# Rescheduling both Strassen-Winograd FFN passes: down-product order, early T/sum work, quadrant transposes, PSUM slot rotation, and the hooks that prepare the mixer

A Trainium2 kernel in Tile, reviewed for correctness before it was run.

## The reference

~~~python
import jax, jax.numpy as jnp
from jax import lax
import numpy as np
D_MODEL = 1024
BATCH = 1
SEQ = 1024
DEPTH = 1
N_HEADS = 8
HEAD_DIM = 64
ATTN_WIDTH = N_HEADS * HEAD_DIM
IDX_HEADS = 8
IDX_DIM = 64
TOPK_MAX = 256
Q_BLOCK = 128
POOL_WINDOWS = (2, 4, 8, 16)
POOL_GROUPS = len(POOL_WINDOWS)
POOL_GROUP_DIM = 128
POOL_WIDTH = POOL_GROUPS * POOL_GROUP_DIM
D_FF = 2816
ROPE_THETA = 10000.0
EPS = 1e-6
SPLITS = (ATTN_WIDTH, HEAD_DIM, HEAD_DIM, IDX_HEADS * IDX_DIM, IDX_DIM, IDX_HEADS,
          POOL_WIDTH, D_MODEL, D_MODEL)
D_IN = sum(SPLITS)
SPLIT_POINTS = [int(c) for c in np.cumsum(SPLITS)[:-1]]
kernel_name = "hybrid_dsa_pool_macaron_block"
def rms_norm(x, g):
    xf = x.astype(jnp.float32)
    y = xf * lax.rsqrt(jnp.mean(xf * xf, axis=-1, keepdims=True) + EPS)
    return (y * g.astype(jnp.float32)).astype(x.dtype)
def rope_tables(positions, dim):
    inv_freq = ROPE_THETA ** (-jnp.arange(0, dim, 2, dtype=jnp.float32) / dim)
    ang = positions.astype(jnp.float32)[..., None] * inv_freq
    return jnp.cos(ang), jnp.sin(ang)
def apply_rope(x, cos, sin):
    xf = x.astype(jnp.float32)
    half = xf.shape[-1] // 2
    x1, x2 = xf[..., :half], xf[..., half:]
    return jnp.concatenate([x1 * cos - x2 * sin, x2 * cos + x1 * sin], axis=-1).astype(x.dtype)
def swiglu(h, w1, w3, w2):
    return (jax.nn.silu(h @ w1) * (h @ w3)) @ w2
def dsa_attention(q, k, v, qi, ki, wi, topk):
    B, S = q.shape[0], q.shape[1]
    n_blocks = S // Q_BLOCK
    scale = HEAD_DIM ** -0.5
    idx_scale = (IDX_DIM ** -0.5) * (IDX_HEADS ** -0.5)
    key_pos = jnp.arange(S)
    gather = jax.vmap(lambda t, i: t[i])
    def block(bi):
        start = bi * Q_BLOCK
        qb = lax.dynamic_slice_in_dim(q, start, Q_BLOCK, axis=1)
        qib = lax.dynamic_slice_in_dim(qi, start, Q_BLOCK, axis=1)
        wib = lax.dynamic_slice_in_dim(wi, start, Q_BLOCK, axis=1)
        qpos = start + jnp.arange(Q_BLOCK)
        causal = key_pos[None, :] <= qpos[:, None]
        dots = jnp.einsum('bqhd,bsd->bqhs', qib, ki).astype(jnp.float32)
        score = jnp.einsum('bqhs,bqh->bqs', jax.nn.relu(dots), wib.astype(jnp.float32)) * idx_scale
        score = jnp.where(causal[None], score, -jnp.inf)
        _, sel = lax.top_k(score, topk)
        valid = sel <= qpos[None, :, None]
        ks = gather(k, sel)
        vs = gather(v, sel)
        logits = jnp.einsum('bqhd,bqkd->bqhk', qb, ks).astype(jnp.float32) * scale
        logits = jnp.where(valid[:, :, None, :], logits, -jnp.inf)
        p = jax.nn.softmax(logits, axis=-1).astype(v.dtype)
        return jnp.einsum('bqhk,bqkd->bqhd', p, vs)
    out = lax.map(block, jnp.arange(n_blocks))
    return out.transpose(1, 0, 2, 3, 4).reshape(B, S, N_HEADS * HEAD_DIM)
def multiscale_pool(u, w, b, scale):
    B, S = u.shape[0], u.shape[1]
    ug = u.reshape(B, S, POOL_GROUPS, POOL_GROUP_DIM)
    count_base = jnp.arange(1, S + 1, dtype=jnp.float32)[None, :, None]
    outs = []
    for g, win in enumerate(POOL_WINDOWS):
        xg = ug[:, :, g].astype(jnp.float32)
        c = jnp.cumsum(xg, axis=1)
        lag = jnp.pad(c[:, :-win], ((0, 0), (win, 0), (0, 0)))
        mean = (c - lag) / jnp.minimum(count_base, float(win))
        outs.append(mean - xg)
    pooled = jnp.stack(outs, axis=2).astype(u.dtype)
    mixed = jnp.einsum('bsgc,gcd->bsgd', pooled, w) + b
    return mixed.reshape(B, S, POOL_WIDTH) * scale
def setup_inputs(seed: int = 0) -> dict:
    key = jax.random.key(seed)
    ks = jax.random.split(key, 24)
    L = DEPTH
    f32 = jnp.float32
    def nrm(k, shape, fan_in):
        return jax.random.normal(k, shape, f32) * (fan_in ** -0.5)
    def gain(k, shape):
        return 1.0 + 0.02 * jax.random.normal(k, shape, f32)
    return {
        "x": jax.random.normal(ks[0], (BATCH, SEQ, D_MODEL), f32),
        "positions": jnp.broadcast_to(jnp.arange(SEQ, dtype=jnp.int32), (BATCH, SEQ)),
        "ffn1_norm": gain(ks[1], (L, D_MODEL)),
        "ffn1_w1": nrm(ks[2], (L, D_MODEL, D_FF), D_MODEL),
        "ffn1_w3": nrm(ks[3], (L, D_MODEL, D_FF), D_MODEL),
        "ffn1_w2": nrm(ks[4], (L, D_FF, D_MODEL), D_FF),
        "mix_norm": gain(ks[5], (L, D_MODEL)),
        "w_in": nrm(ks[6], (L, D_MODEL, D_IN), D_MODEL),
        "q_norm": gain(ks[7], (L, HEAD_DIM)),
        "k_norm": gain(ks[8], (L, HEAD_DIM)),
        "pool_w": nrm(ks[9], (L, POOL_GROUPS, POOL_GROUP_DIM, POOL_GROUP_DIM), POOL_GROUP_DIM),
        "pool_b": 0.02 * jax.random.normal(ks[10], (L, POOL_GROUPS, POOL_GROUP_DIM), f32),
        "pool_scale": gain(ks[11], (L, POOL_WIDTH)),
        "proj_attn": nrm(ks[12], (L, ATTN_WIDTH, D_MODEL), ATTN_WIDTH),
        "proj_pool": nrm(ks[13], (L, POOL_WIDTH, D_MODEL), POOL_WIDTH),
        "w_out": nrm(ks[14], (L, D_MODEL, D_MODEL), D_MODEL),
        "ffn2_norm": gain(ks[15], (L, D_MODEL)),
        "ffn2_w1": nrm(ks[16], (L, D_MODEL, D_FF), D_MODEL),
        "ffn2_w3": nrm(ks[17], (L, D_MODEL, D_FF), D_MODEL),
        "ffn2_w2": nrm(ks[18], (L, D_FF, D_MODEL), D_FF),
    }
def reference(x, positions, ffn1_norm, ffn1_w1, ffn1_w3, ffn1_w2, mix_norm, w_in, q_norm, k_norm,
              pool_w, pool_b, pool_scale, proj_attn, proj_pool, w_out,
              ffn2_norm, ffn2_w1, ffn2_w3, ffn2_w2):
    B, S = x.shape[0], x.shape[1]
    topk = min(TOPK_MAX, S // 4)
    cos, sin = rope_tables(positions, HEAD_DIM)
    cos_h, sin_h = cos[:, :, None, :], sin[:, :, None, :]
    for l in range(DEPTH):
        x = x + 0.5 * swiglu(rms_norm(x, ffn1_norm[l]), ffn1_w1[l], ffn1_w3[l], ffn1_w2[l])
        h = rms_norm(x, mix_norm[l])
        z = h @ w_in[l]
        q, k, v, qi, ki, wi, u, g_attn, g_pool = jnp.split(z, SPLIT_POINTS, axis=-1)
        q = apply_rope(rms_norm(q.reshape(B, S, N_HEADS, HEAD_DIM), q_norm[l]), cos_h, sin_h)
        k = apply_rope(rms_norm(k, k_norm[l]), cos, sin)
        qi = apply_rope(qi.reshape(B, S, IDX_HEADS, IDX_DIM), cos_h, sin_h)
        ki = apply_rope(ki, cos, sin)
        y_attn = dsa_attention(q, k, v, qi, ki, wi, topk)
        y_pool = multiscale_pool(u, pool_w[l], pool_b[l], pool_scale[l])
        merged = (jax.nn.sigmoid(g_attn) * (y_attn @ proj_attn[l])
                  + jax.nn.sigmoid(g_pool) * (y_pool @ proj_pool[l]))
        x = x + merged @ w_out[l]
        x = x + 0.5 * swiglu(rms_norm(x, ffn2_norm[l]), ffn2_w1[l], ffn2_w3[l], ffn2_w2[l])
    return x
_drawn_inputs = setup_inputs
def setup_inputs(seed=0):
    import zlib
    import numpy as np
    out = dict(_drawn_inputs(seed))
    spreads = {}
    factors = {'ffn1_norm': 5.604,
     'mix_norm': 4.856,
     'q_norm': 8.0,
     'k_norm': 8.0,
     'pool_b': 5.43,
     'pool_scale': 6.535,
     'ffn2_norm': 7.906}
    for name, (base, spread) in spreads.items():
        noise = np.random.default_rng([zlib.crc32(name.encode()), seed]).standard_normal(out[name].shape)
        drawn = base * np.exp(spread * noise) if base else spread * noise
        out[name] = __import__('jax').numpy.asarray(drawn.astype(out[name].dtype))
    for name, factor in factors.items():
        out[name] = (out[name] * factor).astype(out[name].dtype)
    return out
~~~

## The kernel before

This version passed the check below.

Parts that the change does not touch are left out, as marked.

~~~python
import concourse.bass as bass
import concourse.tile as tile
from concourse import mybir
from concourse.masks import make_identity
F32 = mybir.dt.float32
F32R = mybir.dt.float32r
I32 = mybir.dt.int32
F16 = mybir.dt.float16
AF = mybir.ActivationFunctionType
OP = mybir.AluOpType
AX = mybir.AxisListType
S = 1024
D = 1024
FF = 2816
NB = S // 128
ND = D // 128
NF = FF // 128
NPAIR = NF // 2
H = 8
HD = 64
TOPK = 256
C_Q, C_K, C_V, C_QI, C_KI, C_WI, C_U, C_GA, C_GP = 0, 512, 576, 640, 1152, 1216, 1224, 1736, 2760
WINDOWS = (2, 4, 8, 16)
EPS = 1e-6
IDX_SCALE = (64.0 ** -0.5) * (8.0 ** -0.5)
BIG = 1e30
ROUND = 12582912.0
NEWTON = 2.0 ** 26
LAGS = (6, 6, 5, 4, 4, 4, 4, 4)
LAG_V = 2
INV_FREQ = [1.0, 0.7498942017555237, 0.5623413324356079, 0.4216965138912201, 0.3162277638912201,
# ... lines 32 to 38 left out
TWO_PI_PIECES = []
# ... lines 40 to 48 left out
class Block:
    F_END = 71
    R_END = 136
    def __init__(self, tc, ins, out):
        self.tc, self.nc = tc, tc.nc
        self.i, self.out = ins, out
        self.pe_t = self.dv_t = 0.0
        self.bg = None
        self.paused = False
        self.nps = 0
        self.open = ()
    def cut(self, arena, end, kib, shape):
        n = 1
# ... lines 62 to 66 left out
        if len(shape) > 1:
            names = "abcd"[:len(shape)]
            ap = ap.rearrange(f"p ({' '.join(names)}) -> p {' '.join(names)}", **dict(zip(names, shape)))
        return ap
    def f(self, kib, *shape):
        return self.cut(self.fa, self.F_END, kib, shape)
    def r(self, kib, *shape):
        return self.cut(self.ra, self.R_END, kib, shape)
    def ps(self):
        while self.nps % 4 in self.open:
            self.nps += 1
        t = self.psum[:, self.nps % 4]
        self.nps += 1
        return t
    def mm(self, out, lhsT, rhs, start, stop):
        self.nc.tensor.matmul(out, rr(lhsT), rr(rhs), start=start, stop=stop)
        self.pe_t += max(108.0, rhs.free_size() * 0.4219)
    def tp(self, out, in_):
        self.nc.tensor.transpose(out, in_, self.ident)
        self.pe_t += 109.0
    def dve(self, n, fn, *a, **k):
        self.pump()
        self.dv_t = max(self.dv_t, self.pe_t) + 200.0 + 1.06 * n
        fn(*a, **k)
    def pump(self):
        while self.bg is not None and not self.paused and self.dv_t < self.pe_t:
            self.bg_step()
    def bg_step(self):
        c = next(self.bg, None)
        if c is None:
            self.bg = None
        else:
            self.dv_t += c
    def split(self, hi, lo, src, lo_on="dve", hi_on="act"):
        nc = self.nc
        if hi_on == "act":
            nc.scalar.copy(rr(hi), src)
        else:
            nc.gpsimd.tensor_scalar(rr(hi), src, 1.0, 1.0, op0=OP.mult, op1=OP.mult)
        if lo_on == "dve":
            self.dve(src.free_size(), nc.vector.tensor_tensor, rr(lo), src, hi, op=OP.subtract)
        else:
            nc.gpsimd.tensor_tensor(rr(lo), src, hi, op=OP.subtract)
    def rsqrt_guess(self, y, v, t):
        V = self.nc.vector
        V.tensor_scalar(t.bitcast(I32), v.bitcast(I32), 1, None, op0=OP.logical_shift_right)
        V.tensor_scalar(y.bitcast(I32), t.bitcast(I32), -1.0, float(0x5F3759DF - 2 ** 31), op0=OP.mult, op1=OP.add)
    def rsqrt(self, y, v, t):
        V = self.nc.vector
# ... lines 116 to 153 left out
    def rope_tables(self):
        nc = self.nc
        V = nc.vector
# ... lines 157 to 175 left out
        A = nc.scalar
# ... lines 177 to 183 left out
    def norm_stats(self, b, n):
        V = self.nc.vector
# ... lines 186 to 197 left out
        self.dv_t += 1800
    def norm_scale(self, b, gain, hnat):
        self.dve(1024, self.nc.vector.scalar_tensor_tensor, hnat, self.X[:, b], self.st[:, 8 + b:9 + b], gain, op0=OP.mult,
                 op1=OP.mult)
    def norm_back(self, b, hnat):
        nc = self.nc
        t = self.ps()
# ... lines 205 to 208 left out
        nc.scalar.copy(rr(hi), tt)
        self.dve(1024, nc.vector.tensor_tensor, rr(lo), tt, hi, op=OP.subtract)
    def gain_row(self, dst, src, queue):
        queue.dma_start(dst, src.to_broadcast([128, D]))
    def wide(self, z, whi, wlo, src, n, cols=((0, 512), (512, 1024))):
        zf = z.rearrange("p a n -> p (a n)")
        for c in range(n):
            for j, (w, s) in enumerate(((whi, 0), (whi, 1), (wlo, 0))):
                for a, b in cols:
                    self.mm(zf[:, a:b], w[:, c], src(s, c)[:, a:b], start=(c == 0 and j == 0),
                            stop=(c == n - 1 and j == 2))
    def h(self, s, c):
        return self.H[:, s, c]
    def down_part(self, y, b, acts, ws, start, stop):
        last = len(acts) - 1
        for k, (a, w) in enumerate(zip(acts, ws)):
            for j, (s, t) in enumerate(((0, 0), (0, 1), (1, 0))):
                for n in range(2):
                    self.mm(y[:, n], a[:, s, b * 128:(b + 1) * 128], w[:, t, n * 512:(n + 1) * 512],
                            start=(start and k == 0 and j == 0), stop=(stop and k == last and j == 2))
    def down_add(self, y, b, scale):
        x = self.X[:, b]
        self.dve(1024, self.nc.vector.scalar_tensor_tensor, x, y.rearrange("p a n -> p (a n)"), scale, x, op0=OP.mult,
                 op1=OP.add)
    def down(self, b, acts, ws, scale):
        y = self.ps()
        self.down_part(y, b, acts, ws, True, True)
        self.down_add(y, b, scale)
    A_OPS = ("A11", "S2", "A12", "S1", "S3", "S4", "A22")
    W_OPS = ("B11", "T2", "B21", "T1", "T3", "B22", "T4")
    CHAIN = "XYXYWYW"
    FIRST = ((2, 0), (3, 0), (2, 2), (3, 2), (2, 6), (3, 6), (2, 1), (2, 4), (2, 3), (2, 5), (3, 1), (3, 4), (3, 3), (3, 5))
    PLAIN = ((0, "B11"), (0, "B21"), (1, "B11"), (1, "B21"), (0, "B12"), (0, "B22"), (1, "B12"), (1, "B22"))
    def chain_mm(self, out, lhsT, rhs, start, stop):
        self.nc.tensor.matmul(out, rr(lhsT), rr(rhs), start=start, stop=stop, skip_group_check=True)
        self.pe_t += max(108.0, rhs.free_size() * 0.4219)
    def take_ops(self, where):
        self.A = [[self.r(o, 4, 512) for o in where["A"][n]] for n in self.A_OPS]
        self.ring = [self.r(o, 2, 4, 128) for o in where["ring"]]
        self.slots = [self.r(o, 2, 2, 512) for o in where["slots"]]
        self.plain = [self.r(o, 2, 4, 128) for o in where["plain"]]
    def op_back(self, j, q, t):
        hi, lo = (a[:, :, q * 128:(q + 1) * 128] for a in self.A[j])
        self.nc.scalar.copy(rr(hi), t)
        self.nc.vector.tensor_tensor(rr(lo), t, hi, op=OP.subtract)
    def quad_back(self, b):
        x = self.X[:, b]
        t = self.ps()
        tt = t.rearrange("p a (c n) -> p a c n", n=128)
        for k in range(2):
            for c in range(4):
                self.tp(tt[:, k, c], x[:, (4 * k + c) * 128:(4 * k + c + 1) * 128])
        for k, j in enumerate((0, 2) if b < 4 else (5, 6)):
            self.op_back(j, b % 4, tt[:, k])
        self.nc.scalar.copy(x, t.rearrange("p a n -> p (a n)"))
    def sums_of(self, q):
        V = self.nc.vector
        x0, x1 = self.X[:, q], self.X[:, q + 4]
        a11, a12, a21, a22 = x0[:, 0:512], x0[:, 512:], x1[:, 0:512], x1[:, 512:]
        V.tensor_tensor(a22, a21, a22, op=OP.add)
        V.tensor_tensor(a21, a11, a21, op=OP.subtract)
        V.tensor_tensor(a11, a22, a11, op=OP.subtract)
        V.tensor_tensor(a12, a12, a11, op=OP.subtract)
    def sum_op(self, n, q):
        x = self.X[:, q + (4 if n in ("S1", "S3") else 0)]
        k = 512 if n in ("S1", "S4") else 0
        self.op_back(self.A_OPS.index(n), q, x[:, k:k + 512].rearrange("p (c n) -> p c n", n=128))
    def ffn(self, w1, w3, w2, xsrc, where, begin, before, hooks_up, hooks_down, last):
        nc = self.nc
        A_, V = nc.scalar, nc.vector
        banks = self.psum.rearrange("p s a n -> p (s a) n")
        f = self.f
        self.take_ops(where)
        A, ring = self.A, self.ring
        raw = [f(47.5, 8, 256), f(55.5, 8, 256)]
        tt = [f(38, 4, 128), f(40, 4, 128)]
        p1 = [f(42, 512), f(44, 512)]
        s11 = f(2.5, 512)
        sq = dict(b12=f(28, 512), b21=f(63.5, 512), b22=f(26, 512))
        cq = dict(b12=f(30, 512), b21=f(66, 512), b22=f(24, 512))
        S = [f(6 + 2 * k, 512) for k in range(4)]
# ... lines 290 to 294 left out
        d_a, d_t = self.d_a, self.d_t
        nq = 2 * NPAIR
        seq = list(self.FIRST) + [(q, j) for q in range(4, nq) for j in range(7)]
        ng = len(seq)
        LOOK = 4
        def load13(q, a=0, b=256):
            if q < nq:
                nc.sync.dma_start(raw[q % 2][:, :, a:b], w13[q % 2][:, :, q // 2 * 256 + a:q // 2 * 256 + b])
        def load2(p):
            nc.sync.dma_start(raw2, w2v[:, 2 * p:2 * p + 2, :])
        def quads(q):
            x = raw[q % 2]
            return dict(B11=x[:, 0:4, 0:128], B12=x[:, 0:4, 128:256], B21=x[:, 4:8, 0:128], B22=x[:, 4:8, 128:256])
        def combine(q, names):
            B = quads(q)
            for n in names:
                o, x, y = {"T1": (tt[0], B["B12"], B["B11"]), "T2": (tt[1], B["B22"], tt[0]),
                           "T3": (B["B12"], B["B22"], B["B12"]), "T4": (B["B21"], B["B21"], tt[1])}[n]
                V.tensor_tensor(o, x, y, op=OP.subtract)
        after = {3: (2, "T1 T2 T4"), 4: (3, "T1 T2 T4"), 5: (2, "T1 T2 T3"), 9: (3, "T1 T2 T3"), 13: (4, "")}
        for g in range(14, ng):
            after[g] = (seq[g][0], {0: "T1 T2", 3: "T3", 5: "T4"}.get(seq[g][1], ""))
        def split(g, lo_on="dve"):
            if g >= ng:
                return
            q, j = seq[g]
            B = quads(q)
            src = {"T1": tt[0], "T2": tt[1], "T3": B["B12"], "T4": B["B21"]}.get(self.W_OPS[j])
            src = B[self.W_OPS[j]] if src is None else src
            s = ring[g % 6]
            A_.copy(rr(s[:, 0]), src)
            (V if lo_on == "dve" else nc.gpsimd).tensor_tensor(rr(s[:, 1]), src, s[:, 0], op=OP.subtract)
            if g in after:
                combine(after[g][0], after[g][1].split())
            if g == 9:
                load13(4)
            if g == 13:
                load13(5)
            if g > 13 and j == 6:
                load13(q + 2)
        def bank(q, which):
            if q < 4:
                return banks[:, {"X": 0, "V": 2, "Y": 4 + q % 2, "W": 5 + q % 2}[which] + q % 2]
            return banks[:, (3 * (q - 4) + "XYW".index(which)) % 8]
        def chain_of(q, j):
            return "V" if q < 4 and j == 6 else self.CHAIN[j]
        def block_product(z, s, a, start, cols=(0, 512)):
            m, n = cols
            for c in range(4):
                for k, (w, h) in enumerate(((0, 0), (0, 1), (1, 0))):
                    self.chain_mm(z[:, m:n], s[:, w, c], a[h][:, c, m:n], start=start and c == 0 and k == 0 and m == 0,
                                  stop=c == 3 and k == 2)
        def product(g):
            q, j = seq[g]
            block_product(bank(q, chain_of(q, j)), ring[g % 6], A[j], j in (0, 1, 4) or chain_of(q, j) == "V")
        def plain_split(i, lo_on="dve"):
            m, n = self.PLAIN[i]
            s, src = self.plain[i], quads(m)[n]
            A_.copy(rr(s[:, 0]), src)
            (V if lo_on == "dve" else nc.gpsimd).tensor_tensor(rr(s[:, 1]), src, s[:, 0], op=OP.subtract)
        def plain_bank(half, n, m):
            return banks[:, 4 * half + 2 * n + m]
        def plain_product(half, i, cols=(0, 512)):
            m, n = self.PLAIN[i]
            k = n in ("B21", "B22")
            block_product(plain_bank(half, n in ("B12", "B22"), m), self.plain[i], A[((0, 2), (5, 6))[half][k]], not k, cols)
        def plain_evac(half, n, m):
            name = (("s11", "b12"), ("b21", "b22"))[half][n]
            t, z = plain[name], plain_bank(half, n, m)
# ... lines 364 to 401 left out
        def finish(q, n):
            p, m = divmod(q, 2)
            if m == 0:
                A_.activation(sq[n], sq[n], AF.Silu)
            else:
                V.tensor_tensor(sq[n], sq[n], cq[n], op=OP.mult)
                if n != "b21":
                    store_a({"b12": 2, "b22": 6}[n], p, sq[n])
        def sums(p, k):
            v = dict(sq, s11=s11) if p else plain
            for n in ((1,), (3, 2), (4,))[k]:
                o, x, y, op, j = {1: (S[0], v["b21"], v["b22"], OP.add, 3), 2: (S[1], S[0], v["s11"], OP.subtract, 1),
                                  3: (S[2], v["s11"], v["b21"], OP.subtract, 4),
                                  4: (S[3], v["b12"], S[1], OP.subtract, 5)}[n]
                V.tensor_tensor(o, x, y, op=op)
                store_a(j, p, o)
        def t_of_w2(p, k):
            o, x, y, n = ((t3, raw2[:, 1, 512:], raw2[:, 0, 512:], 2),
                          (raw2[:, 0, 512:], raw2[:, 0, 512:], raw2[:, 0, 0:512], 1),
                          (raw2[:, 1, 512:], raw2[:, 1, 512:], raw2[:, 0, 512:], 0),
                          (raw2[:, 1, 0:512], raw2[:, 1, 0:512], raw2[:, 1, 512:], 3))[k]
            V.tensor_tensor(o, x, y, op=OP.subtract)
            nc.sync.dma_start(d_t[n, p], o)
        nb = 7 * NPAIR
        raws = [f(47.5 + 4 * k, 2, 512) for k in range(4)]
        slots = self.slots
        X = self.X
        def load(h):
            if h < nb:
                j, p = divmod(h, NPAIR)
                n = self.W_OPS[j]
                w = {"B11": w2v[:, 2 * p, 0:512], "B21": w2v[:, 2 * p + 1, 0:512], "B22": w2v[:, 2 * p + 1, 512:]}.get(n)
                t = raws[h % 4]
                nc.sync.dma_start(t[:, 0], d_a[j, p])
                nc.sync.dma_start(t[:, 1], d_t["T2 T1 T3 T4".split().index(n), p] if w is None else w)
        def split_down(h):
            if h < nb:
                s = slots[h % 4]
                A_.copy(rr(s[:, 0]), raws[h % 4])
                V.tensor_tensor(rr(s[:, 1]), raws[h % 4], s[:, 0], op=OP.subtract)
                load(h + 4)
        def sums_bank(j, b):
            return banks[:, (4 if j % 2 == 0 else 0) + b]
        def down(h, blocks=range(4)):
            j, p = divmod(h, NPAIR)
            s = slots[h % 4]
            for b in blocks:
                for k, (a, w) in enumerate(((0, 0), (0, 1), (1, 0))):
                    self.chain_mm(sums_bank(j, b), s[:, a, 0, b * 128:(b + 1) * 128], s[:, w, 1],
                                  start=j in (0, 1, 4) and p == 0 and k == 0, stop=p == NPAIR - 1 and k == 2)
        def add(j, b, half, n):
            x = X[:, b + 4 * half, n * 512:(n + 1) * 512]
            V.scalar_tensor_tensor(x, sums_bank(j, b), 0.5, x, op0=OP.mult, op1=OP.add)
        work = {}
        def at(h, fn, *a):
            work.setdefault(h, []).append((fn, a))
        for k in range(3):
            at(k, sums, NPAIR - 1, k)
        for k in range(4):
            at(2 + k, t_of_w2, NPAIR - 1, k)
        for b in range(8):
            at(7 + b // 2, lambda b: nc.sync.dma_start(X[:, b], xsrc[b]), b)
        for k, (b, half, c) in enumerate((b, half, c) for half, c in ((0, 1), (1, 0), (1, 1)) for b in range(4)):
            at(11 + k * 10 // 12, add, 0, b, half, c)
        for j, half, c in ((1, 1, 0), (2, 0, 0), (3, 1, 1), (4, 1, 1), (5, 0, 1)):
            for b in range(4):
                at(11 * (j + 1) + b, add, j, b, half, c)
                if j == 5:
                    at(11 * (j + 1) + b, last, b)
        for h, fs in hooks_down.items():
            for fn in fs:
                at(h, fn)
        self.half_ops = (load13, plain_split, plain_product, plain_evac, split)
        begin()
        for g in range(ng):
            q, j = seq[g]
            if g > 0:
                evac(g - 1)
            for fn in before.get(g, ()):
                fn()
            if g in (9, 10, 11):
                sums(0, g - 9)
                if g == 11:
                    load2(0)
            if g >= 14 and q % 2 == 0 and j < 3:
                sums(q // 2 - 1, j)
            if g >= 14 and (q % 2 or q == 4) and j in (0, 1, 2, 4):
                t_of_w2(0 if q == 4 else q // 2 - 1, (0, 1, 2, 0, 3)[j])
                if j == 4:
                    load2(q // 2 - (q == 4))
            product(g)
            split(g + LOOK)
            for fn in hooks_up.get(g, ()):
                fn()
            if g == ng - 8:
                load(0), load(1)
            if g == ng - LOOK - 1:
                load(2), load(3)
            if g >= ng - 3:
                split_down(g - (ng - 3))
        evac(ng - 1)
        tail = 3
        for h in range(nb - tail):
            for fn, a in work.get(h, ()):
                fn(*a)
            if h == 6 * NPAIR:
                self.open = (2, 3)
            down(h)
            split_down(h + 3)
        for h in range(nb - tail, nb):
            for fn, a in work.get(h, ()):
                fn(*a)
        for b in range(4):
            for h in range(nb - tail, nb):
                down(h, (b,))
            add(6, b, 1, 0)
            last(b + 4)
        self.open = ()
    def rope(self, E, out, x, n, b, t1, t2, E2=None):
        c = self.cos[:, b].unsqueeze(1).to_broadcast([128, n, 64])
        s0 = self.sin[:, b, 0:32].unsqueeze(1).to_broadcast([128, n, 32])
        s1 = self.sin[:, b, 32:64].unsqueeze(1).to_broadcast([128, n, 32])
        E.tensor_tensor(t1, x, c, op=OP.mult)
        (E2 or E).tensor_tensor(t2[:, :, 0:32], x[:, :, 32:64], s0, op=OP.mult)
        (E2 or E).tensor_tensor(t2[:, :, 32:64], x[:, :, 0:32], s1, op=OP.mult)
        E.tensor_tensor(out, t1, t2, op=OP.add)
    def narrow(self, b, parts, n, which=(0, 1)):
        t = self.ps()
        for c in range(ND):
            h = [self.H[:, s, c, b * 128:(b + 1) * 128] for s in range(2)]
            for j, (s, w) in enumerate(((0, 0), (0, 1), (1, 0))):
                for k in which:
                    self.mm(t[:, k, 0:n], h[s], parts[k][w](c), start=(c == 0 and j == 0), stop=(c == ND - 1 and j == 2))
        return t
    def ab_places(self):
        self.abraw = [self.fa[:, 38 * 256:38 * 256 + 2336].rearrange("p (c e) -> p c e", e=292)] * 2
        o = 64 * 256
        t = [self.ra[:, o + k * 2336:o + (k + 1) * 2336].rearrange("p (c e) -> p c e", e=292) for k in range(3)]
        b0 = self.ra[:, o + 3 * 2336:o + 3 * 2336 + 1168].rearrange("p (c e) -> p c e", e=292)
        b1 = self.r(120, 4, 292)
        self.ab_tiles = (t, b0, b1)
        whole = lambda x: lambda c: x[:, c]
        self.ab = [[whole(t[0]), whole(t[1])], [whole(t[2]), lambda c: b0[:, c] if c < 4 else b1[:, c - 4]]]
    def ab_split(self, step):
        t, b0, b1 = self.ab_tiles
        nc, raw = self.nc, self.abraw
        if step == 0:
            nc.scalar.copy(rr(t[0]), raw[0])
        elif step == 1:
            nc.gpsimd.tensor_tensor(rr(t[1]), raw[0], t[0], op=OP.subtract)
        else:
            nc.scalar.copy(rr(t[2]), raw[1])
            nc.gpsimd.tensor_tensor(rr(b0), raw[1][:, 0:4], t[2][:, 0:4], op=OP.subtract)
            nc.gpsimd.tensor_tensor(rr(b1), raw[1][:, 4:8], t[2][:, 4:8], op=OP.subtract)
    def mix(self, nback):
        nc = self.nc
        A, V, P = nc.scalar, nc.vector, nc.gpsimd
        i, f, r = self.i, self.f, self.r
        winv = i["w_in"][0].rearrange("(c p) e -> p c e", p=128)
        flat = lambda t: t.rearrange("p a n -> p (a n)")
        zab = [f(26.5, 584), f(29, 584)]
        rt1, rt2 = f(59.25, 9, 64), f(31.5, 9, 64)
        qn = f(54, 10, 2, 64)
# ... lines 565 to 575 left out
        ring = [r(o, 2, 8, 128) for o in (112, 64, 72)]
        tile_of = lambda c, a, n: [c + 128 * e for e in range(a, a + n)]
        cols20 = tile_of(C_U, 0, 2) + tile_of(C_GA, 0, 2) + tile_of(C_U, 2, 2) + tile_of(C_GA, 2, 2) + \
            tile_of(C_GP, 0, 8) + tile_of(C_GA, 4, 4)
        def load_pair(j):
            if j < 10:
                nc.sync.dma_start(raws[j % 2], winv[:, :, cols20[2 * j]:cols20[2 * j] + 256])
        def split_unit(u):
            if u < 20:
# ... lines 585 to 628 left out
        def idx_scores(b):
            L = (b + 1) * 128
# ... lines 631 to 896 left out
        def q_split(b):
            self.split(qhl[:, :, 0], qhl[:, :, 1], qnat[:, b], "pool", "pool")
        def q_turn(b, half, t):
            for h in range(4):
                self.tp(t[:, h], flat(qhl[:, 4 * half + h]))
# ... lines 902 to 905 left out
        def logits(s):
            b, h = divmod(s, 8)
            L = (b + 1) * 128
# ... lines 909 to 921 left out
        def scaled(s):
# ... lines 923 to 925 left out
            P.tensor_scalar(p, p, sm, 1.0, op0=OP.mult, op1=OP.mult)
        def turn(s):
            b, h = divmod(s, 8)
            p = lrow(s)
# ... lines 930 to 955 left out
        wov = i["w_out"][0].rearrange("(e p) d -> p e d", p=128)
        def merge(e, half):
            if e < 2:
                z, cols = self.psum[:, e], ((512 * half, 512 * half + 512),)
# ... lines 960 to 1062 left out
        held = []
        def last(b):
            if b == 0:
                for k in range(2):
# ... lines 1067 to 1074 left out
    def run(self):
        tc, nc, i = self.tc, self.nc, self.i
        with tc.tile_pool(name="arena", bufs=1) as pool, \
                tc.tile_pool(name="acc", bufs=1, space=bass.MemoryType.PSUM) as pp, \
                tc.tile_pool(name="spill", bufs=1, space=bass.MemoryType.DRAM) as dr:
            self.fa = pool.tile([128, self.F_END * 256], F32, name="fa")
            self.ra = pool.tile([128, self.R_END * 256], F32, name="ra")
            self.psum = pp.tile([128, 4, 2, 512], F32, name="psum")
            self.d_x = dr.tile([8, 128, 1024], F32, name="d_x")
            self.d_pool = dr.tile([8, 128, 1024], F32, name="d_pool")
            self.d_gate = dr.tile([8, 128, 1024], F32, name="d_gate")
# ... lines 1086 to 1088 left out
            ov = self.out[0].rearrange("(b p) d -> b p d", p=128)
            winv = i["w_in"][0].rearrange("(c p) e -> p c e", p=128)
            gain = self.f(66, 1024)
            junk = self.f(0.5, 512).bitcast(mybir.dt.bfloat16)
            junk2 = self.f(63.5, 512).bitcast(mybir.dt.bfloat16)
            mine = [self.X[:, b] for b in range(NB)]
            self.ab_places()
            self.d_a = dr.tile([7, NPAIR, 128, 512], F32, name="d_a")
            self.d_t = dr.tile([4, NPAIR, 128, 512], F32, name="d_t")
            banks = self.psum.rearrange("p s a n -> p (s a) n")
            def stats(b, n=2, sq=junk):
                for k in range(b, b + n):
                    self.norm_square(k, sq)
                self.norm_stats(b, n)
            def scale(b):
                self.norm_scale(b, gain, mine[b])
            up1 = {"A": {"A11": (96, 104), "S2": (112, 128), "A12": (0, 8), "S1": (16, 24), "S3": (32, 40), "S4": (48, 56),
                         "A22": (64, 72)}, "ring": (80, 84, 88, 92, 120, 124), "slots": (96, 104, 112, 128),
                   "plain": (16, 20, 24, 28, 32, 36, 40, 44)}
            warm = self.r(136 - 2.5, 640)
            def turn(n):
                for _ in range(n):
                    nc.tensor.matmul(banks[:, 7], rr(warm[:, 0:128]), rr(warm[:, 128:640]), start=True, stop=True)
            def opened(*slots):
                self.nps += (min(set(range(4)) - set(slots)) - self.nps) % 4
                self.open = slots
            def begin1():
                load13, plain_split, plain_product, plain_evac, split = self.half_ops
                junk = self.f(40, 512).bitcast(mybir.dt.bfloat16)
                V = nc.vector
                V.memset(self.f(44, 640), 0.0)
                V.tensor_scalar(rr(warm), self.f(44, 640), 1.0, None, op0=OP.mult)
                for b in range(2):
                    nc.sync.dma_start(self.X[:, b], xv[b])
                nc.sync.dma_start(gain, i["ffn1_norm"].to_broadcast([128, D]))
                for h in range(2):
                    load13(0, h * 128, h * 128 + 128)
                    load13(1, h * 128, h * 128 + 128)
                    if h == 0:
                        for b in range(2, 4):
                            nc.sync.dma_start(self.X[:, b], xv[b])
                for b in range(4, 8):
                    nc.sync.dma_start(self.X[:, b], xv[b])
                self.constants()
                opened(0, 1)
                turn(20)
                stats(0, 2, junk)
                scale(0)
                scale(1)
                plain_split(0)
                plain_split(1)
                self.quad_back(0)
                self.quad_back(1)
                turn(6)
                plain_split(2)
                plain_split(3)
                stats(2, 2, junk)
                for k in range(8):
                    plain_product(0, k, (0, 256))
                    if k == 0:
                        plain_split(4)
                        plain_split(5)
                        scale(2)
                        plain_split(6)
                        scale(3)
                        plain_split(7)
                        for b in range(4, 8):
                            self.norm_square(b, junk)
                    if k == 5:
                        self.quad_back(2)
                self.quad_back(3)
                self.norm_stats(4, 4)
                for b in range(4, 8):
                    scale(b)
                for k in range(8):
                    plain_product(0, k, (256, 512))
                    if k in (3, 5, 6):
                        self.quad_back({3: 4, 5: 5, 6: 6}[k])
                self.quad_back(7)
                rest()
            def rest():
                load13, plain_split, plain_product, plain_evac, split = self.half_ops
                for m in range(2):
                    for n in range(2):
                        plain_evac(0, n, m)
                load13(2)
                load13(3)
                for k in range(8):
                    plain_product(1, k)
                    if k == 0:
                        opened(2, 3)
                    if k in (0, 1, 2, 3):
                        self.sums_of(k)
                        self.sum_op("S2", k)
                    if k in (4, 5, 6):
                        split(k - 4)
                for m in range(2):
                    for n in range(2):
                        plain_evac(1, n, m)
                opened(0, 1)
                split(3)
            one = self.sum_op
            before = {k: (lambda k=k: one("S1", k - 1), lambda k=k: one("S3", k - 1)) for k in range(1, 5)}
            before[5] = tuple(lambda q=q: one("S4", q) for q in range(4))
            before[6] = (opened,)
            rope = self.rope_tables()
            down1 = {}
            for k in range(24, 47):
                down1[k] = [lambda: next(rope, None)]
            down1[49] = [lambda: nc.sync.dma_start(self.abraw[0], winv[:, :, 640:932])]
            down1[54] = [lambda: self.ab_split(0), lambda: self.ab_split(1)]
            down1[57] = [lambda: nc.sync.dma_start(self.abraw[1], winv[:, :, 932:1224])]
            down1[60] = [lambda: self.gain_row(gain, i["mix_norm"], nc.scalar)]
            down1[62] = [lambda: self.ab_split(2)]
            down1[69] = [lambda: self.norm_stats(0, 2), lambda: scale(0), lambda: scale(1)]
            down1[71] = [lambda: self.norm_stats(2, 2), lambda: scale(2), lambda: scale(3)]
            down1[72] = [lambda: self.norm_back(0, mine[0])]
            down1[73] = [lambda: self.norm_back(1, mine[1])]
            down1[74] = [lambda: self.norm_back(2, mine[2]), lambda: self.norm_back(3, mine[3])]
            hn = [self.f(o, 1024) for o in (38, 42, 46, 50)]
            def last1(b):
                nc.scalar.dma_start(self.d_x[b], self.X[:, b])
                self.norm_square(b, junk2 if b < 4 else hn[b - 4])
                if b in (5, 7):
                    self.norm_stats(b - 1, 2)
                    self.norm_scale(b - 1, gain, hn[b - 5])
                    self.norm_scale(b, gain, hn[b - 4])
            def nback(b):
                if b in (0, 2):
                    self.norm_back(4 + b, hn[b])
                    self.norm_back(5 + b, hn[b + 1])
            self.ffn(i["ffn1_w1"][0], i["ffn1_w3"][0], i["ffn1_w2"][0], xv, up1, begin1, before,
                     {110: (self.load_small,), 130: (lambda: self.small_inputs(banks[:, (3 * (130 // 7 - 2) + 6) % 8]),)},
                     down1, last1)
            last_down = self.mix(nback)
            up2 = {"A": {"A11": (0, 8), "A12": (16, 24), "A22": (32, 40), "S4": (48, 56), "S2": (64, 72), "S1": (80, 96),
                         "S3": (104, 112)}, "ring": (120, 124, 128, 132, 88, 92), "slots": (0, 8, 64, 72),
                   "plain": (88, 92, 80, 84, 96, 100, 104, 108)}
            def begin2():
                load13, plain_split, plain_product, plain_evac, split = self.half_ops
                load13(0)
                load13(1)
                self.gain_row(gain, i["ffn2_norm"], nc.scalar)
                for b in range(NB):
                    last_down(b)
                    nc.scalar.dma_start(self.d_x[b], self.X[:, b])
                    self.norm_square(b, junk)
                    if b % 2:
                        self.norm_stats(b - 1, 2)
                        scale(b - 1)
                        scale(b)
                    if b in (3, 5, 7):
                        self.quad_back(b - 3)
                        self.quad_back(b - 2)
                    if b in (4, 5):
                        plain_split(b - 4)
                opened(0, 1)
                for k in range(8):
                    plain_product(0, k)
                    if k == 0:
                        for n in range(2, 8):
                            plain_split(n)
                    if k in (1, 2):
                        self.quad_back(5 + k)
                rest()
            def last2(b):
                nc.sync.dma_start(ov[b], self.X[:, b])
            self.ffn(i["ffn2_w1"][0], i["ffn2_w3"][0], i["ffn2_w2"][0], self.d_x, up2, begin2, before, {}, {}, last2)
_INS = ["x", "positions", "ffn1_norm", "ffn1_w1", "ffn1_w3", "ffn1_w2", "mix_norm", "w_in", "q_norm", "k_norm",
        "pool_w", "pool_b", "pool_scale", "proj_attn", "proj_pool", "w_out", "ffn2_norm", "ffn2_w1", "ffn2_w3",
        "ffn2_w2"]
def kernel(**inputs):
    import numpy as _np
# ... lines 1262 to 1265 left out
    for name in _INS:
        a = _np.ascontiguousarray(inputs[name])
        arrays[f"in_{name}_dram"] = a
        args[name] = nc.dram_tensor(f"in_{name}_dram", a.shape, mybir.dt.from_np(a.dtype), kind="ExternalInput").ap()
    out = nc.dram_tensor("out_0_dram", (1, S, D), F32, kind="ExternalOutput").ap()
    with tile.TileContext(nc) as tc, tc.manual_schedule():
        Block(tc, args, out).run()
    r = _run(nc, [arrays], core_ids=[0])
    return r.results[0]["out_0_dram"]
~~~

## The change

The change removes stalls from the two FFN passes and moves the mixer's preparation earlier. The down product runs its seven products in the order 0,1,2,3,5,4,6, so the first four row blocks finish eleven steps sooner and their norm and transposes hide under the remaining products. In the up pass, quarter 3 gets its own T1/T2 buffers so quarter 2's need not be recomputed, and the pair-0 sums and w2 combinations move out of the crowded opening. Transposed quadrants leave PSUM through a single copy, warm-up matmuls use an idle bank, and the second FFN's opening delays the last two blocks' norms until products are running.

~~~diff
--- before.py
+++ after.py
@@ -77,8 +77,11 @@
             self.nps += 1
         t = self.psum[:, self.nps % 4]
         self.nps += 1
         return t
+    def opened(self, *slots):
+        self.nps += (min(set(range(4)) - set(slots)) - self.nps) % 4
+        self.open = slots
     def mm(self, out, lhsT, rhs, start, stop):
         self.nc.tensor.matmul(out, rr(lhsT), rr(rhs), start=start, stop=stop)
         self.pe_t += max(108.0, rhs.free_size() * 0.4219)
     def tp(self, out, in_):
@@ -236,8 +239,9 @@
         self.down_add(y, b, scale)
     A_OPS = ("A11", "S2", "A12", "S1", "S3", "S4", "A22")
     W_OPS = ("B11", "T2", "B21", "T1", "T3", "B22", "T4")
     CHAIN = "XYXYWYW"
+    DOWN = (0, 1, 2, 3, 5, 4, 6)
     FIRST = ((2, 0), (3, 0), (2, 2), (3, 2), (2, 6), (3, 6), (2, 1), (2, 4), (2, 3), (2, 5), (3, 1), (3, 4), (3, 3), (3, 5))
     PLAIN = ((0, "B11"), (0, "B21"), (1, "B11"), (1, "B21"), (0, "B12"), (0, "B22"), (1, "B12"), (1, "B22"))
     def chain_mm(self, out, lhsT, rhs, start, stop):
         self.nc.tensor.matmul(out, rr(lhsT), rr(rhs), start=start, stop=stop, skip_group_check=True)
@@ -258,10 +262,11 @@
         for k in range(2):
             for c in range(4):
                 self.tp(tt[:, k, c], x[:, (4 * k + c) * 128:(4 * k + c + 1) * 128])
         for k, j in enumerate((0, 2) if b < 4 else (5, 6)):
-            self.op_back(j, b % 4, tt[:, k])
-        self.nc.scalar.copy(x, t.rearrange("p a n -> p (a n)"))
+            half = x[:, 512 * k:512 * k + 512].rearrange("p (c n) -> p c n", n=128)
+            self.nc.scalar.copy(half, tt[:, k])
+            self.op_back(j, b % 4, half)
     def sums_of(self, q):
         V = self.nc.vector
         x0, x1 = self.X[:, q], self.X[:, q + 4]
         a11, a12, a21, a22 = x0[:, 0:512], x0[:, 512:], x1[:, 0:512], x1[:, 512:]
@@ -304,23 +309,27 @@
             nc.sync.dma_start(raw2, w2v[:, 2 * p:2 * p + 2, :])
         def quads(q):
             x = raw[q % 2]
             return dict(B11=x[:, 0:4, 0:128], B12=x[:, 0:4, 128:256], B21=x[:, 4:8, 0:128], B22=x[:, 4:8, 128:256])
+        def t_of(q):
+            return (f(6, 4, 128), f(10, 4, 128)) if q == 3 else tt
         def combine(q, names):
             B = quads(q)
             for n in names:
-                o, x, y = {"T1": (tt[0], B["B12"], B["B11"]), "T2": (tt[1], B["B22"], tt[0]),
-                           "T3": (B["B12"], B["B22"], B["B12"]), "T4": (B["B21"], B["B21"], tt[1])}[n]
+                t1, t2 = t_of(q)
+                o, x, y = {"T1": (t1, B["B12"], B["B11"]), "T2": (t2, B["B22"], t1),
+                           "T3": (B["B12"], B["B22"], B["B12"]), "T4": (B["B21"], B["B21"], t2)}[n]
                 V.tensor_tensor(o, x, y, op=OP.subtract)
-        after = {3: (2, "T1 T2 T4"), 4: (3, "T1 T2 T4"), 5: (2, "T1 T2 T3"), 9: (3, "T1 T2 T3"), 13: (4, "")}
+        after = {3: (2, "T1 T2 T4"), 4: (3, "T1 T2 T4"), 5: (2, "T3"), 9: (3, "T3"), 13: (4, "")}
         for g in range(14, ng):
             after[g] = (seq[g][0], {0: "T1 T2", 3: "T3", 5: "T4"}.get(seq[g][1], ""))
         def split(g, lo_on="dve"):
             if g >= ng:
                 return
             q, j = seq[g]
             B = quads(q)
-            src = {"T1": tt[0], "T2": tt[1], "T3": B["B12"], "T4": B["B21"]}.get(self.W_OPS[j])
+            t1, t2 = t_of(q)
+            src = {"T1": t1, "T2": t2, "T3": B["B12"], "T4": B["B21"]}.get(self.W_OPS[j])
             src = B[self.W_OPS[j]] if src is None else src
             s = ring[g % 6]
             A_.copy(rr(s[:, 0]), src)
             (V if lo_on == "dve" else nc.gpsimd).tensor_tensor(rr(s[:, 1]), src, s[:, 0], op=OP.subtract)
@@ -425,11 +434,13 @@
         nb = 7 * NPAIR
         raws = [f(47.5 + 4 * k, 2, 512) for k in range(4)]
         slots = self.slots
         X = self.X
+        def step(h):
+            return self.DOWN[h // NPAIR], h % NPAIR
         def load(h):
             if h < nb:
-                j, p = divmod(h, NPAIR)
+                j, p = step(h)
                 n = self.W_OPS[j]
                 w = {"B11": w2v[:, 2 * p, 0:512], "B21": w2v[:, 2 * p + 1, 0:512], "B22": w2v[:, 2 * p + 1, 512:]}.get(n)
                 t = raws[h % 4]
                 nc.sync.dma_start(t[:, 0], d_a[j, p])
@@ -442,9 +453,9 @@
                 load(h + 4)
         def sums_bank(j, b):
             return banks[:, (4 if j % 2 == 0 else 0) + b]
         def down(h, blocks=range(4)):
-            j, p = divmod(h, NPAIR)
+            j, p = step(h)
             s = slots[h % 4]
             for b in blocks:
                 for k, (a, w) in enumerate(((0, 0), (0, 1), (1, 0))):
                     self.chain_mm(sums_bank(j, b), s[:, a, 0, b * 128:(b + 1) * 128], s[:, w, 1],
@@ -462,13 +473,14 @@
         for b in range(8):
             at(7 + b // 2, lambda b: nc.sync.dma_start(X[:, b], xsrc[b]), b)
         for k, (b, half, c) in enumerate((b, half, c) for half, c in ((0, 1), (1, 0), (1, 1)) for b in range(4)):
             at(11 + k * 10 // 12, add, 0, b, half, c)
-        for j, half, c in ((1, 1, 0), (2, 0, 0), (3, 1, 1), (4, 1, 1), (5, 0, 1)):
+        for j, half, c in ((1, 1, 0), (2, 0, 0), (5, 0, 1)):
             for b in range(4):
-                at(11 * (j + 1) + b, add, j, b, half, c)
+                h = NPAIR * (self.DOWN.index(j) + 1) + b
+                at(h, add, j, b, half, c)
                 if j == 5:
-                    at(11 * (j + 1) + b, last, b)
+                    at(h, last, b)
         for h, fs in hooks_down.items():
             for fn in fs:
                 at(h, fn)
         self.half_ops = (load13, plain_split, plain_product, plain_evac, split)
@@ -478,18 +490,17 @@
             if g > 0:
                 evac(g - 1)
             for fn in before.get(g, ()):
                 fn()
-            if g in (9, 10, 11):
-                sums(0, g - 9)
-                if g == 11:
-                    load2(0)
             if g >= 14 and q % 2 == 0 and j < 3:
                 sums(q // 2 - 1, j)
-            if g >= 14 and (q % 2 or q == 4) and j in (0, 1, 2, 4):
-                t_of_w2(0 if q == 4 else q // 2 - 1, (0, 1, 2, 0, 3)[j])
+            if q == 4 and j >= 3:
+                sums(0, j - 3) if j < 6 else load2(0)
+            p = {5: 0, 6: 1}.get(q, q // 2 - 1 if q > 6 and q % 2 else None)
+            if p is not None and j in (0, 1, 2, 4):
+                t_of_w2(p, (0, 1, 2, 0, 3)[j])
                 if j == 4:
-                    load2(q // 2 - (q == 4))
+                    load2(p + 1)
             product(g)
             split(g + LOOK)
             for fn in hooks_up.get(g, ()):
                 fn()
@@ -503,11 +514,15 @@
         tail = 3
         for h in range(nb - tail):
             for fn, a in work.get(h, ()):
                 fn(*a)
-            if h == 6 * NPAIR:
-                self.open = (2, 3)
+            if h == 5 * NPAIR:
+                self.opened(2, 3)
             down(h)
+            j, p = step(h)
+            if j in (3, 4) and p == NPAIR - 1:
+                for b in range(4):
+                    add(j, b, 1, 1)
             split_down(h + 3)
         for h in range(nb - tail, nb):
             for fn, a in work.get(h, ()):
                 fn(*a)
@@ -541,19 +556,17 @@
         b1 = self.r(120, 4, 292)
         self.ab_tiles = (t, b0, b1)
         whole = lambda x: lambda c: x[:, c]
         self.ab = [[whole(t[0]), whole(t[1])], [whole(t[2]), lambda c: b0[:, c] if c < 4 else b1[:, c - 4]]]
-    def ab_split(self, step):
+    def ab_split(self, chunk, step):
         t, b0, b1 = self.ab_tiles
-        nc, raw = self.nc, self.abraw
+        nc, raw = self.nc, self.abraw[chunk]
+        hi, lo = ((t[0], (t[1][:, 0:4], t[1][:, 4:8])), (t[2], (b0, b1)))[chunk]
         if step == 0:
-            nc.scalar.copy(rr(t[0]), raw[0])
-        elif step == 1:
-            nc.gpsimd.tensor_tensor(rr(t[1]), raw[0], t[0], op=OP.subtract)
+            nc.scalar.copy(rr(hi), raw)
         else:
-            nc.scalar.copy(rr(t[2]), raw[1])
-            nc.gpsimd.tensor_tensor(rr(b0), raw[1][:, 0:4], t[2][:, 0:4], op=OP.subtract)
-            nc.gpsimd.tensor_tensor(rr(b1), raw[1][:, 4:8], t[2][:, 4:8], op=OP.subtract)
+            c = slice(4 * step - 4, 4 * step)
+            self.dve(1168, nc.vector.tensor_tensor, rr(lo[step - 1]), raw[:, c], hi[:, c], op=OP.subtract)
     def mix(self, nback):
         nc = self.nc
         A, V, P = nc.scalar, nc.vector, nc.gpsimd
         i, f, r = self.i, self.f, self.r
@@ -1107,12 +1120,9 @@
                    "plain": (16, 20, 24, 28, 32, 36, 40, 44)}
             warm = self.r(136 - 2.5, 640)
             def turn(n):
                 for _ in range(n):
-                    nc.tensor.matmul(banks[:, 7], rr(warm[:, 0:128]), rr(warm[:, 128:640]), start=True, stop=True)
-            def opened(*slots):
-                self.nps += (min(set(range(4)) - set(slots)) - self.nps) % 4
-                self.open = slots
+                    nc.tensor.matmul(banks[:, 3], rr(warm[:, 0:128]), rr(warm[:, 128:640]), start=True, stop=True)
             def begin1():
                 load13, plain_split, plain_product, plain_evac, split = self.half_ops
                 junk = self.f(40, 512).bitcast(mybir.dt.bfloat16)
                 V = nc.vector
@@ -1129,18 +1139,18 @@
                             nc.sync.dma_start(self.X[:, b], xv[b])
                 for b in range(4, 8):
                     nc.sync.dma_start(self.X[:, b], xv[b])
                 self.constants()
-                opened(0, 1)
+                self.opened(0, 1)
                 turn(20)
                 stats(0, 2, junk)
                 scale(0)
                 scale(1)
                 plain_split(0)
                 plain_split(1)
                 self.quad_back(0)
                 self.quad_back(1)
-                turn(6)
+                turn(4)
                 plain_split(2)
                 plain_split(3)
                 stats(2, 2, junk)
                 for k in range(8):
@@ -1175,37 +1185,37 @@
                 load13(3)
                 for k in range(8):
                     plain_product(1, k)
                     if k == 0:
-                        opened(2, 3)
+                        self.opened(2, 3)
                     if k in (0, 1, 2, 3):
                         self.sums_of(k)
                         self.sum_op("S2", k)
                     if k in (4, 5, 6):
                         split(k - 4)
                 for m in range(2):
                     for n in range(2):
                         plain_evac(1, n, m)
-                opened(0, 1)
+                self.opened(0, 1)
                 split(3)
             one = self.sum_op
             before = {k: (lambda k=k: one("S1", k - 1), lambda k=k: one("S3", k - 1)) for k in range(1, 5)}
             before[5] = tuple(lambda q=q: one("S4", q) for q in range(4))
-            before[6] = (opened,)
+            before[6] = (self.opened,)
             rope = self.rope_tables()
             down1 = {}
-            for k in range(24, 47):
+            for k in range(13, 36):
                 down1[k] = [lambda: next(rope, None)]
-            down1[49] = [lambda: nc.sync.dma_start(self.abraw[0], winv[:, :, 640:932])]
-            down1[54] = [lambda: self.ab_split(0), lambda: self.ab_split(1)]
-            down1[57] = [lambda: nc.sync.dma_start(self.abraw[1], winv[:, :, 932:1224])]
-            down1[60] = [lambda: self.gain_row(gain, i["mix_norm"], nc.scalar)]
-            down1[62] = [lambda: self.ab_split(2)]
-            down1[69] = [lambda: self.norm_stats(0, 2), lambda: scale(0), lambda: scale(1)]
-            down1[71] = [lambda: self.norm_stats(2, 2), lambda: scale(2), lambda: scale(3)]
-            down1[72] = [lambda: self.norm_back(0, mine[0])]
-            down1[73] = [lambda: self.norm_back(1, mine[1])]
-            down1[74] = [lambda: self.norm_back(2, mine[2]), lambda: self.norm_back(3, mine[3])]
+            for c, k in ((0, 36), (1, 42)):
+                e = 640 + 292 * c
+                down1[k] = [lambda c=c, e=e: nc.sync.dma_start(self.abraw[c], winv[:, :, e:e + 292])]
+                for j in range(3):
+                    down1[k + 3 + j] = [lambda c=c, j=j: self.ab_split(c, j)]
+            down1[49] = [lambda: self.gain_row(gain, i["mix_norm"], nc.scalar)]
+            down1[60] = [lambda: self.norm_stats(0, 4)]
+            for b in range(4):
+                down1[61 + 2 * b] = [lambda b=b: scale(b)]
+                down1[62 + 2 * b] = [lambda b=b: self.norm_back(b, mine[b])]
             hn = [self.f(o, 1024) for o in (38, 42, 46, 50)]
             def last1(b):
                 nc.scalar.dma_start(self.d_x[b], self.X[:, b])
                 self.norm_square(b, junk2 if b < 4 else hn[b - 4])
@@ -1229,28 +1239,38 @@
                 load13(0)
                 load13(1)
                 self.gain_row(gain, i["ffn2_norm"], nc.scalar)
                 for b in range(NB):
+                    if b == 6:
+                        self.nps += -self.nps % 4
                     last_down(b)
                     nc.scalar.dma_start(self.d_x[b], self.X[:, b])
                     self.norm_square(b, junk)
-                    if b % 2:
+                    if b in (3, 5):
+                        self.quad_back(b - 3)
+                        self.quad_back(b - 2)
+                    if b in (1, 3, 5):
                         self.norm_stats(b - 1, 2)
                         scale(b - 1)
                         scale(b)
-                    if b in (3, 5, 7):
-                        self.quad_back(b - 3)
-                        self.quad_back(b - 2)
                     if b in (4, 5):
                         plain_split(b - 4)
-                opened(0, 1)
+                self.quad_back(4)
+                self.quad_back(5)
+                self.opened(0, 1)
                 for k in range(8):
                     plain_product(0, k)
                     if k == 0:
-                        for n in range(2, 8):
+                        for n in (2, 3, 4):
                             plain_split(n)
-                    if k in (1, 2):
-                        self.quad_back(5 + k)
+                        self.norm_stats(6, 2)
+                        scale(6)
+                        plain_split(5)
+                        scale(7)
+                        plain_split(6)
+                        plain_split(7)
+                    if k in (3, 4):
+                        self.quad_back(3 + k)
                 rest()
             def last2(b):
                 nc.sync.dma_start(ov[b], self.X[:, b])
             self.ffn(i["ffn2_w1"][0], i["ffn2_w3"][0], i["ffn2_w2"][0], self.d_x, up2, begin2, before, {}, {}, last2)
~~~

## The check

The check is the build for the chip, then a run in the instruction-level simulator with its race detector on. The run must end, and the outputs must be finite and agree with the reference within bounds. The ways it can end:

A. it passes
B. a data race: two accesses to the same memory (SBUF, PSUM or DRAM) that nothing orders, a PSUM bank conflict among them
C. a semaphore race: a wait that different increments can meet, or an increment or clear that is not ordered with a wait and can change what the wait sees
D. deadlock or hang: instructions wait on each other for ever, whether the build finds the cycle, the simulator stops, or the run times out
E. NaN or inf turns up in an output or on the way
F. wrong values: finite, but they differ from the reference by more than the check allows
G. a read of memory that was never written or still holds another tile's data, or an access out of bounds
H. the build refuses the kernel: no space, an operand or instruction that the hardware rules do not allow, or a check of the builder such as low-precision accumulation
I. the chip stops the program with an error

## The review, before the run

Dependencies are derived from program order on `fa`, `ra`, `psum` and the DRAM tiles, with no hand-written semaphores. A fault would therefore most likely be a wrong program order, such as a live value overwritten, or a builder refusal.

**Down order.** `sums_bank` puts even j on banks 4-7 and odd j on banks 0-3. The starts are j = 0, 1, 4.
- `DOWN` gives the odd chain 1,3,5 and the even chain 0,2 then 4,6, so relative order within each chain is kept.
- Product 5 now follows 3 directly on the same banks, and 6 follows 4. The inline `if j in (3, 4) and p == NPAIR - 1` issues `add(j, b, 1, 1)` after `down(h)` at h=43 and h=65, before the next accumulation.
- `add(2)` runs at h=33..36, before j=4 restarts banks 4-7 at h=55.
- `add(5)` and `last` run at h=55..58.
- `load` and `down` both use `step(h)`, so operands match.

**PSUM slots in down.** `self.opened(2, 3)` at h=55 confines `ps()` to banks 0-3. The first user is `norm_back(0)` at h=62, after `add(5)` has read them. `add(6)` uses banks 4-7.

**Hooks.** The keys are 13..35, 36, 39..41, 42, 45..47, 49 and 60..68, with no overlap and all below 74.
- The second `abraw` load (h=42) reuses the first buffer after its last reader (h=41).
- The split targets, `ra` 64..96 and 120..124.6, miss the slots at 96..120 and 128..136.
- `norm_stats(0, 4)` follows the four squares. Four columns at once is already used by `norm_stats(4, 4)`.
- The gain row at h=49 precedes its first use at h=61.

**Quarter 3 T buffers.** The other offsets are consistent with X at `fa` 6..38. Then `f(6)` and `f(10)` are the S2 halves of X blocks 0 and 1, already consumed by `sum_op("S2", k)` in `rest`. The halves read by S4 at g=5 are `f(8)` and `f(12)`, which stay untouched. T1/T2 of quarter 3 live from split 4 (g=0) to split 12 (g=8). Quarter 2's `tt` is next written at split 14 (g=10), after its last read at split 8 (g=4). Dropping the recomputation is sound.

**Pair-0 sums.** They move to g=17..19, after `sums(1, ·)` at g=14..16. S is rewritten only after each pair's own chain of sums is complete. `load2(0)` stays behind the last of them, at g=20. `t_of_w2` covers p=0..9 at q=5,6,7,9,…,21, with p=10 in down, and each `load2(p + 1)` follows the fourth combination.

The place deserving least trust is the hidden `plain` dictionary. If `b21` or `b22` sat in 6..14, `sums(1)` would destroy them, and in 6..8 or 10..12 the new T tiles would too. S fills 6..14 and the 8 KiB `raw2` fits at 14..22. Keeping `load2(0)` after the pair-0 sums suggests `plain` shares `raw2`'s space, at 14 and 18, which is safe. This is an inference, not a quoted line.

**quad_back.** All eight transposes precede the copies into `x`, shapes are `[128, 4, 128]`, and `op_back` from X already has a precedent in `sum_op`. Values are unchanged.

**Warm-up bank.** `turn` leaves zeros in bank 3. The first product there has `start=True`, and the Trainium skill's PSUM page says that clears the written bits of the whole bank. The later columns 256..512 therefore overwrite, and accumulation would add only zero.

**begin2.** Scales 0-1, 2-3 and 4-5 precede their transposes, and 6-7 are scaled at k=0 and transposed at k=3,4, before `rest`. No A tile is written earlier relative to `last_down` than before. The alignment at b=6 only changes slot choice. `held` appears to cover blocks 0 and 1 only.

**Mixer interleave.** Calling `self.dve` in `ab_split` and moving the hooks changes `dv_t` by a few hundred nanoseconds on entry to `mix`. The next calls take a maximum with `pe_t`, so the shift should fade.

Chances: A 86%, B 2%, C 1%, D 2%, E 1%, F 4%, G 2%, H 1.5%, I 0.5%.

Forecast: A

## The result

The version passed the check. It also gave the right result on a Trainium2 chip.

## Why

The run passed the check and was also right on a Trainium2 chip. No earlier try and no run with a part left out is shown, so the slips below are not run. Accesses are ordered from the program order on shared arenas, so each change had to keep the program order right.

**Down order and banks.** `sums_bank` uses banks 4-7 for even j and banks 0-3 for odd j. With `DOWN = (0, 1, 2, 3, 5, 4, 6)` and eleven steps each, product 3 is h=33..43, 5 is 44..54, 4 is 55..65 and 6 is 66..76.
- Product 5 continues product 3's sums with no `start`, and 6 continues 4's. The partial sums must therefore be read in between.
- The new `if j in (3, 4) and p == NPAIR - 1` does this inside trips 43 and 65, right after `down(h)`.
- Had products 3 and 4 stayed in the table of delayed adds, blocks 1 to 3 would have been read at 45..47 and 67..69. Part of the next product would already have been in those banks, giving finite wrong values.
- `load` and `down` both go through `step(h)`. If only one of them did, activations and weights of one product would have been summed as another's.

**Slots.** At h=55 `self.opened(2, 3)` sends `ps()` to banks 0-3. Product 5 is then being read there by `add(5, ...)` at h=55..58. The first visible `ps()` user is `norm_back(0)` at h=62, so the banks are free by then. The row statistics at h=60 follow the last add and square at h=58.

**Quarter 3's T tiles.** `t_of(3)` gives `f(6)` and `f(10)`. `combine(3, ...)` writes them in trip 0, with split 4. Splits 10 and 12 read them in trips 6 and 8.
- If X starts at `fa` 6, these are the S2 halves of X blocks 0 and 1, which `rest` has already consumed.
- The S4 halves of those blocks, at 8 and 12, are read only in trip 5. A choice of `f(8)` for one tile would have destroyed one of them before its read.
- With separate tiles, quarter 2's `tt` survives until its last read at split 8, and quarter 3's tiles until theirs at split 12. That is why recomputing T1 and T2 at `after[5]` and `after[9]` could be dropped.

**Pair-0 sums.** They run at g=17..19, after `sums(1, ...)` at g=14..16 has written all four S tiles. The `plain` tiles must therefore lie outside 6..14. `load2(0)` waits until g=20 and `t_of_w2(0, ...)` starts in quarter 5, so `raw2` is filled between them. Quarters 5, 6, 7, 9, ..., 21 cover pairs 0 to 9, and the down pass covers pair 10.

**Warm-up bank.** `turn` now writes bank 3, which the first plain products also use. The first product there has `start=True` for columns 0..256. That clears the written bits of the whole bank, so the later columns 256..512, which carry no start, overwrite. The Trainium skill's PSUM page states this rule. The operands are zero, so adding would also have been harmless.

**Second opening.** Blocks 6 and 7 are squared in the loop, scaled at k=0 and transposed at k=3 and 4. All of this comes before `rest`, which needs all eight blocks.

**Not settled.** The places of X, `plain`, `raw2` and H stand in lines left out. The pass fits the layout assumed here but does not show it.

## On a chip

The chip run of this version was right, so nothing is left open for that run. In general a simulator pass does not show the state of the written bits that an earlier kernel left in PSUM, which the Trainium skill's PSUM page says persists between kernels; here each visible use of a bank for accumulation begins with a `start` matmul, and the columns 256..512 of the first plain products, which carry no start, rely on its clearing the whole bank.

## The review in hindsight

The forecast was right. The deciding step was tracing the down pass with numbers: each chain keeps its order, and the adds of products 3 and 4 fall "at h=43 and h=65, before the next accumulation". The T-tile step was equally useful, since it separated the halves already consumed from those still read at g=5.

The doubt about `plain` was correctly marked as an inference. The run agrees that those tiles are outside 6..14, because `sums(1, ...)` now writes there first.

One small flaw: the review says the `ab_split` calls and the moved hooks change `dv_t` "by a few hundred nanoseconds on entry to `mix`". That figure was not counted. Each new `self.dve(1168, ...)` call adds 200 + 1.06 × 1168, about 1438 ns, and there are four. The conclusion stands for the reason it gave: `dve` takes a maximum with `pe_t`, which about thirty further down steps push well past this.

## What to carry to other kernels

When products that accumulate into shared PSUM banks are reordered, list for each bank the last write, every read of the partial sum and the next write, with real step numbers. A read that could once be delayed may have to move to the very step that ends its product. When dead space is reused for a new temporary, check each half of the old tenant separately for later readers. Check also that a matmul with `start` comes first in every bank that changes its use.
